# A change to a kernel

A Trainium2 kernel in raw Bass. Each change is traced through the code before it is run; then its result is given, and at the end why.

## The inputs

From the reference program:

~~~python
D_MODEL = 1024
BATCH = 1
SEQ = 1024
DEPTH = 2
N_A = DEPTH // 2
N_B = DEPTH - N_A
HEAD_DIM = 64
N_MAIN_HEADS = 12
D_MAIN = N_MAIN_HEADS * HEAD_DIM
N_MEM_HEADS = 4
D_MEMH = N_MEM_HEADS * HEAD_DIM
D_MIX = D_MAIN + D_MEMH
MEM_LEN = 256
D_DECAY_LORA = 64
D_AAA_LORA = 64
D_GATE_LORA = 160
D_SHIFT = 3 * D_MAIN + D_DECAY_LORA + D_AAA_LORA + D_GATE_LORA
D_IN_A = D_SHIFT + D_MEMH
D_IN_B = 2 * D_MAIN + D_MEMH
D_KV = 2 * D_MAIN + N_MAIN_HEADS
D_FF = 256 * (-(-8 * D_MODEL // (3 * 256)))
BLOCK_Q = 128
RMS_EPS = 1e-6
GN_EPS = 64e-5
ATTN_SCALE = HEAD_DIM ** -0.5
NEG_INF = -1e30
kernel_name = "rwkv7_fox_yoco_memory_hybrid"
_drawn_inputs = setup_inputs
def setup_inputs(seed: int = 0) -> dict:
    key = jax.random.key(seed)
    ks = iter(jax.random.split(key, 40))
    f32 = jnp.float32
    def nrm(shape, scale):
        return jax.random.normal(next(ks), shape, f32) * scale
    def gain(shape):
        return 1.0 + nrm(shape, 0.02)
    d = D_MODEL
    return {
        "x": nrm((BATCH, SEQ, d), 1.0),
        "mem": nrm((BATCH, MEM_LEN, d), 1.0),
        "mix_norm": gain((DEPTH, d)),
        "w_out": nrm((DEPTH, D_MIX, d), 0.5 * D_MIX ** -0.5),
        "mem_norm": gain((DEPTH, d)),
        "w_mem_kv": nrm((DEPTH, d, 2 * D_MEMH), d ** -0.5),
        "mem_q_gain": gain((DEPTH, HEAD_DIM)),
        "mem_k_gain": gain((DEPTH, HEAD_DIM)),
        "ffn_norm": gain((DEPTH, d)),
        "w_gate_up": nrm((DEPTH, d, 2 * D_FF), d ** -0.5),
        "w_down": nrm((DEPTH, D_FF, d), 0.5 * D_FF ** -0.5),
        "a_w_in": nrm((N_A, d, D_IN_A), d ** -0.5),
        "a_mu": jax.random.uniform(next(ks), (N_A, D_SHIFT), f32),
        "a_w0": nrm((N_A, D_MAIN), 0.5),
        "a_w_up": nrm((N_A, D_DECAY_LORA, D_MAIN), 0.1),
        "a_a0": nrm((N_A, D_MAIN), 0.5),
        "a_a_up": nrm((N_A, D_AAA_LORA, D_MAIN), 0.5 * D_AAA_LORA ** -0.5),
        "a_g_up": nrm((N_A, D_GATE_LORA, D_MAIN), D_GATE_LORA ** -0.5),
        "a_k_k": 0.85 + nrm((N_A, D_MAIN), 0.05),
        "a_k_a": 1.0 + nrm((N_A, D_MAIN), 0.05),
        "a_r_k": nrm((N_A, N_MAIN_HEADS, HEAD_DIM), 0.1),
        "a_lnx_g": gain((N_A, D_MAIN)),
        "a_lnx_b": nrm((N_A, D_MAIN), 0.02),
        "kv_norm": gain((d,)),
        "w_kv": nrm((d, D_KV), d ** -0.5),
        "b_f": 2.0 + nrm((N_MAIN_HEADS,), 0.5),
        "k_gain": gain((HEAD_DIM,)),
        "b_w_in": nrm((N_B, d, D_IN_B), d ** -0.5),
        "b_q_gain": gain((N_B, HEAD_DIM)),
    }
def setup_inputs(seed=0):
    import zlib
    import numpy as np
    out = dict(_drawn_inputs(seed))
    spreads = {}
    factors = {'mix_norm': 5.516,
     'mem_norm': 27.988,
     'mem_q_gain': 27.265,
     'mem_k_gain': 28.731,
     'ffn_norm': 20.93,
     'a_k_k': 64.0,
     'a_k_a': 3.89,
     'a_lnx_g': 64.0,
     'a_lnx_b': 64.0,
     'kv_norm': 50.464,
     'k_gain': 155.452,
     'b_q_gain': 51.049,
     'a_w0': 2.811,
     'a_w_up': 3.545,
     'b_f': 9.479}
    for name, (base, spread) in spreads.items():
        noise = np.random.default_rng([zlib.crc32(name.encode()), seed]).standard_normal(out[name].shape)
        drawn = base * np.exp(spread * noise) if base else spread * noise
        out[name] = __import__('jax').numpy.asarray(drawn.astype(out[name].dtype))
    for name, factor in factors.items():
        out[name] = (out[name] * factor).astype(out[name].dtype)
    return out
~~~

## The kernel

This version passes the check below. Parts that the changes do not touch are left out, as marked.

~~~python
from contextlib import ExitStack
from collections import namedtuple
import math
import numpy as np
import concourse.bass as bass
from concourse import mybir
ALU = mybir.AluOpType
ACT = mybir.ActivationFunctionType
F32 = mybir.dt.float32
F32R = mybir.dt.float32r
AX_X = mybir.AxisListType.X
P = 128
D = 1024
KT = D // P
T = 1024
TT = T // P
HALF = 512
M = 256
HD = 64
D_MAIN = 768
PAIRS = D_MAIN // P
MEM_PAIRS = 2
D_FF = 2816
FT = D_FF // P
# ... lines 25 to 28 left out
C = 64
# ... lines 30 to 39 left out
LEVELS = 5
# ... lines 41 to 43 left out
def shape_constants():
# ... lines 45 to 67 left out
    place, at = {}, 0
    for k, v in out.items():
        place[k] = (at, at + v.shape[1])
        at += v.shape[1]
    return np.concatenate(list(out.values()), 1), place
class Program:
# ... lines 74 to 93 left out
        self.vector_link = self.sem("vector_link")
# ... lines 95 to 104 left out
    def linker(self, engine, semaphore):
        done = [0]
        def link(instruction):
            done[0] += 1
            instruction.then_inc(semaphore, 1)
            engine.wait_ge(semaphore, done[0])
        return link
    def sb(self, ctx, name, shape, dt=F32, side="left"):
        return ctx.enter_context(self.nc.sbuf_tensor(name, shape, dt, side=side))
    def strip(self, w, row0, tiles, col0, cols=P):
        return (w[row0:row0 + tiles * P, col0:col0 + cols].rearrange("(k p) c -> p k c", p=P), tiles, cols)
    def list_units(self):
        i = self.ins
        self.strips, self.units, self.block_at = [], [], []
# ... lines 119 to 149 left out
        for l in range(2):
# ... lines 151 to 161 left out
            for f in range(FT):
                gate, up = (self.strip(i["w_gate_up"][l], 0, KT, o + f * P) for o in (0, D_FF))
# ... lines 164 to 175 left out
        for u, _ in self.block_at:
# ... lines 177 to 186 left out
        src, tiles, cols, _ = self.strips[s]
# ... lines 188 to 201 left out
        _, tiles, cols, _ = self.strips[s]
# ... lines 203 to 240 left out
    def early_sums(self, dve, u, parts=(0, 1)):
        unit, before = self.units[u], self.units[u - 1]
        a11, _, s2, s1, _, _, a22 = (self.block_source(unit.first + i) for i in range(7))
# ... lines 244 to 253 left out
        _, _, s2, _, s3, s4, a22 = (self.block_source(unit.first + i) for i in range(7))
# ... lines 255 to 268 left out
    def plain_gemm(self, pe, u, banks, operand, kind="fm", width=T, before_k=None):
# ... lines 270 to 272 left out
        mm = None
        tiles = sum(unit.sizes)
        n = min(width, HALF)
        parts = width // n
# ... lines 277 to 302 left out
    def halves(self, hi, lo, width=T):
# ... lines 304 to 323 left out
            self.ps = ctx.enter_context(nc.psum_tensor("ps", [P, 8, HALF], F32))
# ... lines 325 to 375 left out
    def const(self, name):
        a, b = self.place[name]
        return self.k[:, a:b]
    def mask_ht(self, name):
        return self.const(name).rearrange("p (a b c) -> p a b c", a=1, b=1).broadcast_to([P, 2, 2, C])
    def phase_load(self):
        nc, ins, ps = self.nc, self.ins, self.ps
        with ExitStack() as scope:
# ... lines 384 to 451 left out
            def _(dve):
                link = self.linker(dve, self.vector_link)
# ... lines 454 to 482 left out
                nc.tensor.transpose(ps[:, 4, 0:rows], stage[0:rows, :], self.const("ident")[0:rows, 0:rows]).then_inc(params_turned, 1)
# ... lines 484 to 505 left out
        nc, ps = self.nc, self.ps
# ... lines 507 to 528 left out
        return before if i in (0, 2) else None
# ... lines 530 to 551 left out
    def norm_and_gemm(self, block, name, plan, work, gain):
        nc, ps = self.nc, self.ps
        sq, rms, scaled, evac = (work[n] for n in ("sq", "rms", "scaled", "evac"))
# ... lines 555 to 564 left out
        stored = [sem(f"stored{r}") for r in range(3)]
# ... lines 566 to 577 left out
        before = lambda i, kind: kinds[:i].count(kind)
# ... lines 579 to 773 left out
        def _(act):
            link = self.linker(act, soft)
            self.norm_act(act, gain, sq)
            for i, (kind, c) in enumerate(plan[:taken]):
# ... lines 778 to 812 left out
                if i in heads:
                    act.wait_ge(head_sums, j + 1)
                    nc.scalar.activation(sq[:, j % 2, 0:w], self.bank2(3)[:, 0:w], ACT.Sqrt, scale=1.0 / HD,
                                         bias=self.const("rms_eps")).then_inc(head_root, 1)
# ... lines 817 to 824 left out
        def _(dve):
            link = self.linker(dve, self.vector_link)
# ... lines 827 to 829 left out
            for i, (kind, c) in enumerate(plan[:taken]):
# ... lines 831 to 847 left out
                if i >= 3 and kind not in ("shift", "vt"):
                    dve.wait_ge(stored[i % 3], 16 * (i // 3))
                if kind == "shift":
                    mu = self.param("mu", c) if c < 20 else self.param("mu_last")
                    j = before(i, "shift")
                    nc.vector.tensor_tensor(scaled[:, j % 2, :], u, rms[:], ALU.mult).then_inc(self.psum_free, 1)
                    dve.wait_ge(self.psum_free, i + 1)
                    dve.wait_ge(shifted, j + 1)
                    nc.vector.scalar_tensor_tensor(
                        out=out[:, 1:T], in0=scaled[:, j % 2, 0:T - 1], scalar=mu, in1=out[:, 1:T], op0=ALU.mult, op1=ALU.add).then_inc(formed, 1)
# ... lines 858 to 864 left out
                elif kind == "vt":
# ... lines 866 to 868 left out
                    nc.vector.tensor_tensor(scaled[:, j % 2, :], u, rms[:], ALU.mult).then_inc(self.psum_free, 1)
# ... lines 870 to 927 left out
                        mm = nc.tensor.transpose(ps[:, 6 + t // 4, (t % 4) * P:(t % 4 + 1) * P], scaled[:, j % 2, t * P:(t + 1) * P], self.const("ident"))
# ... lines 929 to 944 left out
    def bank2(self, slot):
        return self.ps[:, 2 * slot:2 * slot + 2, :].rearrange("p b c -> p (b c)")
    def phase_project(self):
        nc, ps, X, st, bh, bl, tokens = self.nc, self.ps, self.X, self.st, self.bh, self.bl, self.tokens
        u0, end = self.first["proj"], self.first["out1"]
        N = len(PROJ_PAIRS)
# ... lines 951 to 974 left out
        with ExitStack() as ctx:
            self.phase_begins("proj")
            sg = self.sem
# ... lines 978 to 981 left out
            snapped, summed, scaled = sg("snapped"), sg("summed"), sg("scaled")
            head_sq, head_sums, head_root, head_rn, head_out = (sg("head_" + n) for n in ("sq", "sums", "root", "rn", "out"))
            v_turned, v_out, gate_out = sg("v_turned"), sg("v_out"), sg("gate_out")
            stored = [[sg(f"stored{r}_{i}") for i in range(2)] for r in range(2)]
# ... lines 986 to 988 left out
            def _(sp):
                def store(p, i):
# ... lines 991 to 998 left out
                    sp.dma_start(two(dst), out(p, i)).then_inc(stored[p % 2][i] if p < N else self.gates_kept, 16)
                def first_operands():
# ... lines 1001 to 1003 left out
                    for r in range(2):
                        for i in range(2):
                            sp.wait_ge(stored[r][i], 16 * len(range(r or 2, max(wanted) + 1, 2)))
# ... lines 1007 to 1027 left out
                for r in range(2):
                    for i in range(2):
                        sp.wait_ge(stored[r][i], 16 * len(range(r or 2, N, 2)))
# ... lines 1031 to 1038 left out
            def _(act):
# ... lines 1040 to 1047 left out
                def square_head(j):
                    p, i = heads[j]
                    act.wait_ge(scaled, scale_no(p, i))
# ... lines 1051 to 1053 left out
                def root_head(j):
                    act.wait_ge(head_sums, j + 1)
                    nc.scalar.activation(head_work(j), ps[:, 6:8, :], ACT.Sqrt, scale=1.0 / HD, bias=self.const("rms_eps")).then_inc(head_root, 1)
                def open_gate(p, i):
                    act.wait_ge(scaled, scale_no(p, i))
# ... lines 1059 to 1080 left out
                nc.scalar.activation(tokens[:, 0, :], tokens[:, 1, :], ACT.Sqrt, scale=1.0 / D, bias=self.const("rms_eps")).then_inc(self.root, 1)
# ... lines 1082 to 1092 left out
                for p in range(1, N + 1):
# ... lines 1094 to 1102 left out
                    if p > 1:
                        act.wait_ge(self.block_done, j + 1)
                        if p > 2:
                            act.wait_ge(stored[p % 2][0], 16 * ((p - 1) // 2))
# ... lines 1107 to 1119 left out
                    if p > 1:
                        act.wait_ge(self.block_done, j + 4)
                        if p > 2:
                            act.wait_ge(stored[p % 2][1], 16 * ((p - 1) // 2))
# ... lines 1124 to 1157 left out
            def _(dve):
# ... lines 1159 to 1166 left out
                def scale(p, i):
# ... lines 1168 to 1173 left out
                    tt(out(p, i), out(p, i), rms, ALU.mult).then_inc(scaled, 1)
# ... lines 1175 to 1205 left out
                nc.vector.tensor_copy(tokens[:, 0, :], ps[:, 6, 0:TT]).then_inc(sums_joined, 1)
                dve.wait_ge(sums_joined, 1)
                tt(tokens[:, 1, :], tokens[:, 0, :], ps[:, 6, TT:2 * TT], ALU.add).then_inc(sums_joined, 1)
# ... lines 1209 to 1252 left out
            def _(pe):
# ... lines 1254 to 1270 left out
                def column_sums(at, semaphore):
                    for t in range(TT):
                        tokens_at = slice(t * P, (t + 1) * P)
                        parts = (acc[:, tokens_at], square[:, tokens_at], kept_flat[t // 4][:, (t % 4) * P:(t % 4 + 1) * P])
# ... lines 1275 to 1297 left out
                def turn_values(p):
                    pe.wait_ge(scaled, scale_no(p, 1))
# ... lines 1300 to 1342 left out
    def phase_rwkv(self):
        nc, ins, ps = self.nc, self.ins, self.ps
        STEPS = T // 256
        S = PAIRS * STEPS
        NC = T // C
        with ExitStack() as ctx:
# ... lines 1349 to 1380 left out
            mem_in, gates_in = sem("mem_in"), sem("gates_in")
# ... lines 1382 to 1401 left out
            last = len(self.a_plan) - 1
# ... lines 1403 to 1405 left out
            ident = self.const("ident")
# ... lines 1407 to 1414 left out
            place = lambda s, l: (s + 1) % STEPS * LEVELS + l - 1
# ... lines 1416 to 1433 left out
            def _(sp):
# ... lines 1435 to 1455 left out
                sp.wait_ge(mem_in, 3 * 16 * MEM_PAIRS)
            @block.tensor
            def _(pe):
                mmul = nc.tensor.matmul
                def side_product(bank, parts, semaphore):
# ... lines 1461 to 1528 left out
                def norm_spread(p, j):
                    pe.wait_ge(gn_rn, p + 1)
                    last = p == PAIRS - 1
# ... lines 1532 to 1537 left out
                    spread_half(j, 6 + j if last else 7, small_gn[:, 1, :]).then_inc(gn_bc, 1)
# ... lines 1539 to 1703 left out
            def _(act):
# ... lines 1705 to 1810 left out
                nc.scalar.activation(y[:, 1, :], y[:, 0, :], ACT.Copy, scale=self.param("one_minus_mu", strip)).then_inc(strip_kept, 1)
# ... lines 1812 to 1830 left out
            def _(pool):
                def roots(buffer, done):
                    nc.gpsimd.tensor_tensor(buffer[:, 1, :], buffer[:, 0, :], self.const("minus_half"), ALU.pow).then_inc(done, 1)
                link = self.linker(pool, pool_link)
# ... lines 1835 to 1894 left out
            def _(dve):
                link = self.linker(dve, self.vector_link)
                tt, stt, ts = nc.vector.tensor_tensor, nc.vector.scalar_tensor_tensor, nc.vector.tensor_scalar
                def prepare(p, stage, j=0):
# ... lines 1899 to 1909 left out
                    elif stage == "k":
                        dve.wait_ge(rate_done, p + 1)
                        dve.wait_ge(kk_used, 2 * p + 2)
                        link(tt(kp, kp, tmp[:], ALU.mult))
# ... lines 1914 to 1916 left out
                    elif stage == "b_decay":
                        dve.wait_ge(cum_ready, p + 1)
                        dve.wait_ge(rate_done, p + 1)
                        link(tt(ap, ap, cum[:], ALU.mult))
# ... lines 1921 to 1937 left out
                def group_norm(p, stage, j=0):
# ... lines 1939 to 1945 left out
                    elif stage == "bonus":
                        dve.wait_ge(gn_formed, 2 * p + 2)
                        link(tt(yp, yp, bonus[:, p % 3, :], ALU.add))
# ... lines 1949 to 1951 left out
                def side_work(s, l):
                    w, r = window(s), place(s, l)
# ... lines 1954 to 2001 left out
                def tail(o, i):
                    p, q = o // STEPS, o % STEPS
                    four = lambda x: x.rearrange("p (t b) c -> p b t c", t=2)
                    if i == "gh":
# ... lines 2006 to 2008 left out
                        decay = kept(p)[:, 4 * q:4 * q + 4].rearrange("p (t b c) -> p b t c", t=2, c=1).broadcast_to([P, 2, 2, C])
                        tt(four(hmat[:]), pair_banks(4, 4 * C, 0), decay, ALU.mult).then_inc(gh_ready, 1)
# ... lines 2011 to 2037 left out
                dve.wait_ge(self.block_done, self.done(self.first["in_a"] + last))
                tt(y[:, 0, :], self.bank2(strip_bank), self.mix_rms[:], ALU.mult).then_inc(strip_scaled, 1)
                piece(0, 4)
                nc.vector.memset(dec[:, :, 0:1], 1.0)
                link(nc.vector.memset(runs[:], 1.0))
                link(nc.vector.memset(chunks(runs[:])[:, :, 0:1], 0.0))
                dve.wait_ge(strip_kept, 1)
                stt(out=y[:, 1, 1:T], in0=y[:, 0, 0:T - 1], scalar=self.param("mu", strip), in1=y[:, 1, 1:T],
# ... lines 2046 to 2069 left out
                            piece(s + 1, 3)
                        side_work(s, l)
                        if s + 1 < S and l in (1, 5):
                            piece(s + 1, {1: 2, 5: 4}[l])
                        if o >= 0 and l >= 3:
                            tail(o, {3: 0, 4: 2, 5: "y"}[l])
                group_norm(PAIRS - 1, "ms")
                for j in range(2):
                    group_norm(PAIRS - 1, "scale", j)
                group_norm(PAIRS - 1, "bonus")
                group_norm(PAIRS - 1, "out")
        self.phase_over()
    def spread(self, cols, slot, tiles=TT):
        nc, ps = self.nc, self.ps
        for t in range(tiles):
            for h in range(2):
                mm = nc.tensor.matmul(ps[h * HD:(h + 1) * HD, 2 * slot + t // 4, (t % 4) * P:(t % 4 + 1) * P],
                                      cols[:, 2 * t + h:2 * t + h + 1].broadcast_to([P, HD]), self.const("ident"), start=True, stop=True)
        return mm
    def fox_operands(self, b):
        flat = lambda x: x.rearrange("p a c -> p (a c)").bitcast(F32)
        bh = self.bh
        return (flat(bh[:, 3 * b, 0:2, :]), flat(bh[:, 3 * b, 2:4, :]), flat(bh[:, 3 * b + 1, 0:2, :]), flat(bh[:, 3 * b + 1, 2:4, :]),
                bh[:, 3 * b + 2, :, :].rearrange("p (h a) c -> p h (a c)", h=2).bitcast(F32))
    def phase_fox(self):
        nc, ps = self.nc, self.ps
        with ExitStack() as ctx:
            sb = lambda n, shape: self.sb(ctx, f"fox_{n}", shape)
            self.phase_begins("fox")
# ... lines 2099 to 2111 stand in the diff
            units = [(p, t) for p in range(PAIRS) for t in (7, 3, 6, 2, 5, 1, 4, 0)]
            N = len(units)
# ... lines 2114 to 2119 stand in the diff
            def _(sp):
                for p in range(1, PAIRS):
                    b = p % 2
                    if p >= 2:
                        sp.wait_ge(stored, 2 * (p - 1))
                    if p == 2:
                        sp.wait_ge(self.gates_kept, 2 * 16)
                    sp.dma_start(q[b], self.u_dram[p]).then_inc(qk_in, 16)
                    sp.dma_start(k[b], self.kv_dram[p]).then_inc(qk_in, 16)
                    sp.dma_start(decay[b], self.c_dram[2 * p:2 * p + 2, :].partition_broadcast(P)).then_inc(rest_in, 16)
                    sp.dma_start(v[b].rearrange("p a c -> p (a c)"), self.kv_dram[6 + p]).then_inc(rest_in, 16)
                    sp.dma_start(gate[b], self.u_dram[6 + p]).then_inc(rest_in, 16)
                    if p == 1:
                        for s in self.late_loads:
                            self.load_strip(sp, s)
                    sp.wait_ge(qk_in, 32 * p)
                    sp.wait_ge(rest_in, 48 * p)
                self.fetch_mem(sp, 1, 12, mem_in)
# ... lines 2138 to 2152 stand in the diff
                def scores(n):
                    p, t = units[n]
# ... lines 2155 to 2167 stand in the diff
                    if n % TT == 0:
                        rest_wait(pe, p)
                    pe.wait_ge(copied_d, turns(n + 1))
                    pe.wait_ge(copied_a, turns(n + 1))
                    if n % 4 == 0:
# ... lines 2173 to 2192 stand in the diff
                            pe.wait_ge(copied_d, turns(n))
                        else:
                            pe.wait_ge(copied_a, turns(n))
                        for j in range(t + 1):
                            mm = nc.tensor.transpose(ps[:, 4 + h, j * P:(j + 1) * P], prob[:, n % 2, h, j * P:(j + 1) * P], self.const("ident"))
                        mm.then_inc((turned_d, turned_a)[h], 1)
                def spread_shares(g):
                    pe.wait_ge(shared, g + 1)
                    for u in range(8):
                        mm = mmul(ps[hs[u % 2], 7, u // 2 * P:(u // 2 + 1) * P], share[:, g % 2, u:u + 1].broadcast_to([P, HD]),
                                  self.const("ident"), start=True, stop=True)
                    mm.then_inc(spread, 1)
                for i in range(N + 2):
                    if i < N:
                        scores(i)
                    if 1 <= i <= N:
# ... lines 2209 to 2218 stand in the diff
                def turned_copy(n, h):
                    t = units[n][1]
# ... lines 2221 to 2228 stand in the diff
                for i in range(N + 1):
                    for h in range(2):
                        if i >= 1:
# ... lines 2232 to 2298 stand in the diff
        name = f"mem{layer}"
        with ExitStack() as ctx:
            sb = lambda n, shape: self.sb(ctx, f"{name}_{n}", shape)
            self.phase_begins(name)
            sg = self.sem
            MT = M // P
            q, k, v = self.X[:, PAIRS:KT, :], self.mem_k, self.mem_v
            prob, prob_t = sb("prob", [P, 3, 2, M]), sb("prob_t", [P, 2, 2 * MT, P])
            least = sb("least", [P, 2, 2])
            total, share = sb("total", [P, 2, 8]), sb("share", [P, 2, 8])
            scale = sb("scale", [P, 2, HALF])
            scored, lowest, exped = sg("scored"), sg("lowest"), sg("exped")
            turned, copied = sg("turned"), sg("copied")
            shared, spread, scaled, summed, stored = sg("shared"), sg("spread"), sg("scaled"), sg("summed"), sg("stored")
            block = ctx.enter_context(nc.Block())
            refill = range(self.block_upto, self.first_block(self.first["out0"]) + 6) if layer == 0 else range(0)
            loads = self.loads_after(refill.stop) if layer == 0 else []
            units = [(p, t) for p in range(MEM_PAIRS) for t in range(TT)]
            N = len(units)
            hs = (slice(0, HD), slice(HD, P))
            scores = lambda n: ps[:, n % 2 * 2:n % 2 * 2 + 2, 0:M]
            turns = lambda n: ps[:, 4 + n % 2, :]
            outs, shares = ps[:, 6, :], ps[:, 7, :]
            @block.sync
            def _(sp):
                for s in loads:
                    self.load_strip(sp, s)
            @block.gpsimd
            def _(pool):
# ... lines 2328 to 2330 left out
            def _(pe):
                mmul = nc.tensor.matmul
                def score(n):
                    p, t = units[n]
                    if n >= 2:
                        pe.wait_ge(exped, n - 1)
                    for h in range(2):
                        mm = mmul(scores(n)[:, h, :], q[hs[h], p, t * P:(t + 1) * P], k[hs[h], p, :], start=True, stop=True)
                    mm.then_inc(scored, 1)
                def turn(n):
                    pe.wait_ge(exped, n + 1)
                    if n >= 2:
                        pe.wait_ge(copied, n - 1)
                    for h in range(2):
                        for j in range(MT):
                            at = MT * h + j
                            mm = nc.tensor.transpose(turns(n)[:, at * P:(at + 1) * P], prob[:, n % 3, h, j * P:(j + 1) * P], self.const("ident"))
                    mm.then_inc(turned, 1)
                def values(n):
# ... lines 2350 to 2352 left out
                    if n % 4 == 0 and g >= 1:
                        pe.wait_ge(stored, g)
                    for j in range(MT):
                        for h in range(2):
                            mm = mmul(outs[hs[h], n % 4 * P:(n % 4 + 1) * P], v[:, p, j, hs[h]], prob_t[:, n % 2, MT * h + j, :],
# ... lines 2358 to 2360 left out
                def spread_shares(g):
                    pe.wait_ge(shared, g + 1)
                    if g >= 1:
                        pe.wait_ge(scaled, g)
                    for u in range(8):
                        mm = mmul(shares[hs[u % 2], u // 2 * P:(u // 2 + 1) * P], share[:, g % 2, u:u + 1].broadcast_to([P, HD]),
                                  self.const("ident"), start=True, stop=True)
                    mm.then_inc(spread, 1)
                for i in range(N + 2):
                    if i < N:
                        score(i)
                    if 1 <= i <= N:
                        turn(i - 1)
                        if i % 4 == 0:
                            spread_shares(i // 4 - 1)
# ... lines 2376 to 2378 left out
            def _(act):
                for i in range(N + 2):
                    n = i
                    if n < N:
                        act.wait_ge(lowest, n + 1)
# ... lines 2384 to 2387 left out
                        for h in range(2):
                            u = 2 * (n % 4) + h
                            last = nc.scalar.activation(prob[:, n % 3, h, :], scores(n)[:, h, :], ACT.Exp, bias=least[:, n % 2, h:h + 1], scale=-1.0,
                                                        accum_out=total[:, n // 4 % 2, u:u + 1])
                        last.then_inc(exped, 1)
                    if i % 4 == 0 and i >= 4:
                        g = i // 4 - 1
                        act.wait_ge(spread, g + 1)
                        if g >= 2:
                            act.wait_ge(stored, g - 1)
                        nc.scalar.activation(scale[:, g % 2, :], shares, ACT.Copy).then_inc(scaled, 1)
                    if i % 2 == 0 and 2 <= i < 2 + 2 * PAIRS:
                        c = i // 2 - 1
                        nc.scalar.activation(self.hh[:, c, :], self.X[:, c, :], ACT.Copy).then_inc(self.h_hi, 1)
            @block.vector
            def _(dve):
                for i in range(N + 2):
                    n = i
                    if n < N:
                        dve.wait_ge(scored, n + 1)
                        if n >= 2:
                            dve.wait_ge(exped, n - 1)
                        nc.vector.tensor_reduce(least[:, n % 2, :], scores(n), AX_X, ALU.min).then_inc(lowest, 1)
                    n = i - 1
                    if 0 <= n < N and n % 4 == 3:
                        g = n // 4
                        dve.wait_ge(exped, n + 1)
                        if g >= 2:
                            dve.wait_ge(spread, g - 1)
                        nc.vector.reciprocal(share[:, g % 2, :], total[:, g % 2, :]).then_inc(shared, 1)
                    if 0 <= n < N:
                        dve.wait_ge(turned, n + 1)
                        nc.vector.tensor_copy(prob_t[:, n % 2].rearrange("p a c -> p (a c)"), turns(n)).then_inc(copied, 1)
# ... lines 2421 to 2424 left out
                    if i % 4 == 1 and i >= 5:
# ... lines 2426 to 2428 left out
                        dve.wait_ge(scaled, g + 1)
                        nc.vector.tensor_tensor(self.X[:, PAIRS + p, (t - 3) * P:(t + 1) * P], outs, scale[:, g % 2, :], ALU.mult).then_inc(stored, 1)
# ... lines 2431 to 2433 left out
    def phase_out_and_ffn(self, l, scope, kept_scope):
        nc, ps = self.nc, self.ps
        self.st = self.sb(scope, f"stage{l}", [P, HK, HALF])
        acc = self.st[:, 0:2, :].rearrange("p a c -> p (a c)")
        s0 = self.first[f"out{l}"]
        with ExitStack() as ctx:
            self.alloc_h(ctx, f"o{l}")
            sq = self.sb(ctx, f"sq_o{l}", [P, 2, T])
# ... lines 2442 to 2464 left out
            def _(act):
                for k in range(PAIRS, KT):
                    nc.scalar.activation(self.hh[:, k, :], self.X[:, k, :], ACT.Copy).then_inc(self.h_hi, 1)
                for k in range(KT - 1):
# ... lines 2469 to 2473 left out
                    nc.scalar.activation(self.X[:, k, :], self.X[:, k, :], ACT.Copy, scale=self.param(f"ffn_norm{l}", k))
            @block.vector
            def _(dve):
# ... lines 2477 to 2480 left out
                for i in range(KT):
                    dve.wait_ge(self.block_done, self.done(s0 + i))
                    nc.vector.tensor_tensor(self.X[:, i, :], self.X[:, i, :], self.bank2(i % 3), ALU.add).then_inc(self.psum_free, 1)
# ... lines 2484 to 2498 left out
    def phase_ffn(self, l, acc, scope, kept_scope):
        nc, ps, X, st = self.nc, self.ps, self.X, self.st
# ... lines 2501 to 2506 left out
        with ExitStack() as ctx:
            self.bh = self.sb(kept_scope, f"b_hi{l}", [P, 7, HK, HALF], F32R, "right" if l == 0 else "left")
# ... lines 2509 to 2512 left out
            sg = self.sem
            rms_spread, t_formed, t_hi, t_lo = sg("rms_spread"), sg("t_formed"), sg("t_hi"), sg("t_lo")
            snapped, summed, scaled, silu_done = sg("snapped"), sg("summed"), sg("scaled"), sg("silu")
# ... lines 2516 to 2524 left out
            gate = lambda f: X[:, 4 + 2 * (f % 2):6 + 2 * (f % 2), H2]
# ... lines 2526 to 2653 left out
            def _(act):
# ... lines 2655 to 2660 left out
                def silu(f):
                    act.wait_ge(scaled, f + 1)
                    nc.scalar.activation(gate(f), gate(f), ACT.Silu).then_inc(silu_done, 1)
# ... lines 2664 to 2672 left out
                for k in range(KT):
                    if k == 2:
                        nc.scalar.activation(staged(1), X[:, KT - 1, :], ACT.Square).then_inc(self.squared, 1)
                    if k == KT - 1:
                        act.wait_ge(self.strip_kept, 16 * (l + 1))
                        act.wait_ge(self.squared, 1)
                        nc.scalar.activation(X[:, k, :], X[:, k, :], ACT.Copy, scale=self.param(f"ffn_norm{l}", k)).then_inc(self.squared, 1)
# ... lines 2680 to 2682 left out
                nc.scalar.activation(tokens[:, 0, :], ps[:, 6, 0:TT], ACT.Sqrt, scale=1.0 / D, bias=self.const("rms_eps")).then_inc(self.root, 1)
# ... lines 2684 to 2688 left out
                copy(gate(0), ps[:, 0:2, :]).then_inc(snapped, 1)
# ... lines 2690 to 2699 left out
                for f in range(1, FT):
# ... lines 2701 to 2710 left out
                    copy(gate(f)[:, 0, :], ps[:, b, :]).then_inc(snapped, 1)
# ... lines 2712 to 2715 left out
                    copy(gate(f)[:, 1, :], ps[:, b, :]).then_inc(snapped, 1)
# ... lines 2717 to 2772 left out
            def _(dve):
# ... lines 2774 to 2778 left out
                def scale_gate(f):
# ... lines 2780 to 2784 left out
                    tt(gate(f), gate(f), rms, ALU.mult).then_inc(scaled, 1)
                def scale_up(f):
# ... lines 2787 to 2790 left out
                    tt(up(f), up(f), gate(f), ALU.mult).then_inc(act_full, 1)
# ... lines 2792 to 2870 left out
                for f in range(1, FT):
                    j, b = first(f), base(f + 1)
                    last = f == FT - 1
# ... lines 2874 to 2878 left out
                    tt(gate(f)[:, 0, :], gate(f)[:, 0, :], ps[:, b + 2, :], ALU.add).then_inc(summed, 1)
# ... lines 2880 to 2890 left out
                    tt(gate(f)[:, 1, :], gate(f)[:, 1, :], ps[:, b + 1, :], ALU.add).then_inc(summed, 1)
# ... lines 2892 to 3047 left out
    def phase_store(self):
        nc, ps = self.nc, self.ps
        with ExitStack() as ctx:
# ... lines 3051 to 3065 left out
            def _(dve):
                link = self.linker(dve, self.vector_link)
                for t in range(0, TT, 2):
                    dve.wait_ge(turned, t + 1)
                    nc.vector.tensor_copy(xo[:, t, :], self.bank2(t % 4)).then_inc(even_out, 1)
            @block.scalar
            def _(act):
                for t in range(1, TT, 2):
                    act.wait_ge(turned, t + 1)
                    nc.scalar.activation(xo[:, t, :], self.bank2(t % 4), ACT.Copy).then_inc(odd_out, 1)
            @block.sync
            def _(sp):
# ... lines 3078 to 3080 left out
                sp.wait_ge(out_stored, 16 * TT)
# ... lines 3082 to 3084 left out
def kernel(**inputs):
# ... lines 3086 to 3088 left out
    consts, place = shape_constants()
# ... lines 3090 to 3096 left out
    program.place = place
# ... lines 3098 to 3100 left out
~~~

## The check

Each version is built for the chip and then run in the instruction-level simulator with its race detector on. The run must end, and the outputs must be finite and agree with the reference within bounds. A version can fail by a data race, a semaphore race, a deadlock, NaN or inf, wrong values, a read of memory that it has not written, or a refusal by the build. The simulator fills memory that was never written with NaN and refuses most reads of bytes that still belong to an earlier tile.

## Change 1, to the kernel above

~~~diff
--- before.py
+++ after.py
@@ -2099,13 +2099,14 @@
             sg = self.sem
             q, k, v, gate, decay = zip(*(self.fox_operands(b) for b in range(2)))
             v = [x.rearrange("p (a c) -> p a c", a=TT) for x in v]
-            decay_masked = sb("decay_masked", [P, 2, 2, T])
+            future = sb("future", [P, HALF])
+            decay_masked = sb("decay_masked", [P, 3, 2, HALF])
             prob, prob_t = sb("prob", [P, 2, 2, T]), sb("prob_t", [P, 2, 2, TT, P])
             least = sb("least", [P, 2, 2, 2])
             total, share = sb("total", [P, 2, 8]), sb("share", [P, 2, 8])
             scale = sb("scale", [P, 2, HALF])
-            qk_in, rest_in, masked, mem_in = sg("qk_in"), sg("rest_in"), sg("masked"), sg("mem_in")
-            scored, lowest, exped = sg("scored"), sg("lowest"), sg("exped")
+            qk_in, rest_in, masked, mem_in, future_link = sg("qk_in"), sg("rest_in"), sg("masked"), sg("mem_in"), sg("future_link")
+            scored, reduced, exped = sg("scored"), sg("reduced"), sg("exped")
             turned_d, turned_a, copied_d, copied_a = sg("turned_d"), sg("turned_a"), sg("copied_d"), sg("copied_a")
             shared, spread, scaled, summed, stored = sg("shared"), sg("spread"), sg("scaled"), sg("summed"), sg("stored")
             block = ctx.enter_context(nc.Block())
@@ -2114,6 +2115,16 @@
             hs = (slice(0, HD), slice(HD, P))
             wide = lambda n: units[n][1] >= 4
             turns = lambda n: sum(2 if wide(m) else 1 for m in range(n))
+            by_dve = lambda n: {7: 4, 6: 3, 5: 2, 4: 2}[units[n][1]]
+            parts = [(n, a) for n in range(N) for a in range(2 if wide(n) else 1)]
+            part_at = {x: i for i, x in enumerate(parts)}
+            last_part = lambda n: 1 if wide(n) else 0
+            part_keys = lambda n, a: (a * HALF, min((units[n][1] + 1) * P, (a + 1) * HALF))
+            part_bank = lambda n, a, h: ps[:, 2 * h + part_at[n, a] % 2, 0:part_keys(n, a)[1] - part_keys(n, a)[0]]
+            reductions = {x: i + 1 for i, x in enumerate((n, h, a) for n in range(N) for h in range(2) for a in range(2 if wide(n) else 1))}
+            place = lambda n: 3 - n % 4
+            four_tiles = lambda x, n: x.rearrange("p (b s c) -> p s b c", b=2, c=P)[:, 2 * (1 - n // 4 % 2):2 * (1 - n // 4 % 2) + 2]
+            as_tiles = lambda x: x.rearrange("p (s b c) -> p s b c", b=2, c=P)
             def rest_wait(engine, p):
                 engine.wait_ge(rest_in if p else self.fox_rest, 48 * max(p, 1))
             @block.sync
@@ -2138,15 +2149,18 @@
                 sp.wait_ge(mem_in, 3 * 16 * MEM_PAIRS)
             @block.gpsimd
             def _(pool):
-                future = self.const("future")
-                for p in range(PAIRS):
-                    rest_wait(pool, p)
-                    if p >= 2:
-                        pool.wait_ge(lowest, 2 * TT * (p - 1))
-                    for _, t in units[TT * p:TT * (p + 1)]:
-                        at = slice(t * P, (t + 1) * P)
-                        for h in range(2):
-                            nc.gpsimd.tensor_tensor(decay_masked[:, p % 2, h, at], decay[p % 2][:, h, at], future, ALU.add).then_inc(masked, 1)
+                link = self.linker(pool, future_link)
+                nc.gpsimd.memset(future[:, 0:HALF - P], 0.0)
+                link(nc.gpsimd.tensor_copy(future[:, HALF - P:HALF], self.const("future")))
+                for n, (p, t) in enumerate(units):
+                    if n % TT == 0:
+                        rest_wait(pool, p)
+                    lo, hi = part_keys(n, last_part(n))
+                    for h in range(2):
+                        if n >= 3:
+                            pool.wait_ge(reduced, reductions[n - 3, h, last_part(n - 3)])
+                        nc.gpsimd.tensor_tensor(decay_masked[:, n % 3, h, 0:hi - lo], decay[p % 2][:, h, lo:hi],
+                                                future[:, HALF - (hi - lo):HALF], ALU.add).then_inc(masked, 1)
             @block.tensor
             def _(pe):
                 mmul = nc.tensor.matmul
@@ -2155,13 +2169,14 @@
                     b = p % 2
                     if n % TT == 0:
                         pe.wait_ge(qk_in if p else self.fox_first, 32 * max(p, 1))
-                    nk = (t + 1) * P
-                    pe.wait_ge(lowest, 2 * n)
-                    for c in range(0, nk, HALF):
-                        w = min(HALF, nk - c)
+                    for a in range(last_part(n) + 1):
+                        lo, hi = part_keys(n, a)
+                        if part_at[n, a] >= 2:
+                            m, c = parts[part_at[n, a] - 2]
+                            pe.wait_ge(reduced, reductions[m, 1, c])
                         for h in range(2):
-                            mm = mmul(ps[:, 2 * h + c // HALF, 0:w], q[b][hs[h], t * P:(t + 1) * P], k[b][hs[h], c:c + w], start=True, stop=True)
-                    mm.then_inc(scored, 1)
+                            mm = mmul(part_bank(n, a, h), q[b][hs[h], t * P:(t + 1) * P], k[b][hs[h], lo:hi], start=True, stop=True)
+                        mm.then_inc(scored, 1)
                 def values(n):
                     p, t = units[n]
                     b = p % 2
@@ -2173,20 +2188,21 @@
                         pe.wait_ge(stored, n // 4)
                     for j in range(t + 1):
                         for h in range(2):
-                            mm = mmul(ps[hs[h], 6, n % 4 * P:(n % 4 + 1) * P], v[b][:, j, hs[h]], prob_t[:, n % 2, h, j, :], start=(j == 0), stop=(j == t))
+                            mm = mmul(ps[hs[h], 6, place(n) * P:(place(n) + 1) * P], v[b][:, j, hs[h]], prob_t[:, n % 2, h, j, :], start=(j == 0), stop=(j == t))
                     if n % 4 == 3:
                         mm.then_inc(summed, 1)
                 def turn(n, h):
                     p, t = units[n]
                     pe.wait_ge(exped, 2 * n + h + 1)
                     if wide(n):
+                        d = by_dve(n)
                         pe.wait_ge(copied_d, turns(n) + h)
-                        for j in range(4):
+                        for j in range(d):
                             mm = nc.tensor.transpose(ps[:, 4, j * P:(j + 1) * P], prob[:, n % 2, h, j * P:(j + 1) * P], self.const("ident"))
                         mm.then_inc(turned_d, 1)
                         pe.wait_ge(copied_a, turns(n) + h)
-                        for j in range(4, t + 1):
-                            mm = nc.tensor.transpose(ps[:, 5, (j - 4) * P:(j - 3) * P], prob[:, n % 2, h, j * P:(j + 1) * P], self.const("ident"))
+                        for j in range(d, t + 1):
+                            mm = nc.tensor.transpose(ps[:, 5, (j - d) * P:(j - d + 1) * P], prob[:, n % 2, h, j * P:(j + 1) * P], self.const("ident"))
                         mm.then_inc(turned_a, 1)
                     else:
                         if h == 0:
@@ -2209,10 +2225,10 @@
                         turn(i - 1, 0)
                     if i >= 2:
                         values(i - 2)
+                        if i % 4 == 1:
+                            spread_shares(i // 4 - 1)
                     if 1 <= i <= N:
                         turn(i - 1, 1)
-                        if i % 4 == 0:
-                            spread_shares(i // 4 - 1)
             @block.scalar
             def _(act):
                 flat = lambda x: x.rearrange("p a c -> p (a c)")
@@ -2221,8 +2237,9 @@
                     if h == 0 and n >= 2:
                         act.wait_ge(copied_a, turns(n - 1))
                     if wide(n):
+                        d = by_dve(n)
                         act.wait_ge(turned_a, turns(n) + h + 1)
-                        nc.scalar.activation(flat(prob_t[:, n % 2, h, 4:t + 1, :]), ps[:, 5, 0:(t - 3) * P], ACT.Copy).then_inc(copied_a, 1)
+                        nc.scalar.activation(flat(prob_t[:, n % 2, h, d:t + 1, :]), ps[:, 5, 0:(t + 1 - d) * P], ACT.Copy).then_inc(copied_a, 1)
                     elif h == 1:
                         act.wait_ge(turned_a, turns(n) + 1)
                         nc.scalar.activation(flat(prob_t[:, n % 2, h, 0:t + 1, :]), ps[:, 5, 0:(t + 1) * P], ACT.Copy).then_inc(copied_a, 1)
@@ -2232,67 +2249,70 @@
                             turned_copy(i - 1, h)
                         if i < N:
                             n, nk = i, (units[i][1] + 1) * P
-                            act.wait_ge(lowest, 2 * n + h + 1)
+                            act.wait_ge(reduced, reductions[n, h, last_part(n)])
                             if n >= 8 and n % 4 == 0 and h == 0:
                                 act.wait_ge(shared, n // 4 - 1)
-                            u = 2 * (n % 4) + h
+                            u = 2 * place(n) + h
                             nc.scalar.activation(prob[:, n % 2, h, 0:nk], prob[:, n % 2, h, 0:nk], ACT.Exp, bias=least[:, n % 2, h, 1:2], scale=-1.0,
                                                  accum_out=total[:, n // 4 % 2, u:u + 1]).then_inc(exped, 1)
             @block.vector
             def _(dve):
-                link = self.linker(dve, self.vector_link)
                 flat = lambda x: x.rearrange("p a c -> p (a c)")
-                for i in range(N + 3):
-                    n = i - 2
-                    if 0 <= n < N and n % 4 == 3:
-                        p, t = units[n]
-                        dve.wait_ge(spread, n // 4 + 1)
-                        for m in range(4):
-                            last = nc.vector.tensor_tensor(scale[:, n // 4 % 2, m * P:(m + 1) * P], ps[:, 7, m * P:(m + 1) * P],
-                                                           gate[p % 2][:, units[n - 3 + m][1] * P:(units[n - 3 + m][1] + 1) * P], ALU.mult)
-                        last.then_inc(scaled, 1)
-                    n = i
-                    if n < N:
-                        p, t = units[n]
-                        nk = (t + 1) * P
-                        dve.wait_ge(masked, 2 * (n + 1))
-                        dve.wait_ge(scored, n + 1)
-                        if n >= 2:
+                def reduce(n, h):
+                    p, t = units[n]
+                    if n % TT == 0 and h == 0:
+                        rest_wait(dve, p)
+                    for a in range(last_part(n) + 1):
+                        lo, hi = part_keys(n, a)
+                        last = a == last_part(n)
+                        dve.wait_ge(scored, part_at[n, a] + 1)
+                        if a == 0 and h == 0 and n >= 2:
                             dve.wait_ge(turned_d, turns(n - 1))
                             dve.wait_ge(turned_a, turns(n - 1))
-                    for h in range(2):
-                        if n < N:
-                            s = self.bank2(h)
-                            if t:
-                                link(nc.vector.tensor_tensor_reduce(
-                                    out=prob[:, n % 2, h, 0:nk - P], in0=s[:, 0:nk - P], in1=decay[p % 2][:, h, 0:nk - P], scale=1.0, scalar=3e38,
-                                    op0=ALU.add, op1=ALU.min, accum_out=least[:, n % 2, h, 0:1]))
-                            nc.vector.tensor_tensor_reduce(
-                                out=prob[:, n % 2, h, nk - P:nk], in0=s[:, nk - P:nk], in1=decay_masked[:, p % 2, h, nk - P:nk], scale=1.0,
-                                scalar=least[:, n % 2, h, 0:1] if t else 3e38, op0=ALU.add, op1=ALU.min,
-                                accum_out=least[:, n % 2, h, 1:2]).then_inc(lowest, 1)
-                        m = n - 1
-                        if 0 <= m < N:
-                            tm = units[m][1]
-                            if wide(m):
-                                dve.wait_ge(turned_d, turns(m) + h + 1)
-                                nc.vector.tensor_copy(flat(prob_t[:, m % 2, h, 0:4, :]), ps[:, 4, :]).then_inc(copied_d, 1)
-                            elif h == 0:
-                                dve.wait_ge(turned_d, turns(m) + 1)
-                                nc.vector.tensor_copy(flat(prob_t[:, m % 2, h, 0:tm + 1, :]), ps[:, 4, 0:(tm + 1) * P]).then_inc(copied_d, 1)
-                    n = i - 1
-                    if 0 <= n < N and n % 4 == 3:
+                        if last:
+                            dve.wait_ge(masked, 2 * n + h + 1)
+                        if a:
+                            dve.wait_ge(reduced, reductions[n, h, 0])
+                        nc.vector.tensor_tensor_reduce(
+                            out=prob[:, n % 2, h, lo:hi], in0=part_bank(n, a, h),
+                            in1=decay_masked[:, n % 3, h, 0:hi - lo] if last else decay[p % 2][:, h, lo:hi], scale=1.0,
+                            scalar=least[:, n % 2, h, 0:1] if a else 3e38, op0=ALU.add, op1=ALU.min,
+                            accum_out=least[:, n % 2, h, 1:2] if last else least[:, n % 2, h, 0:1]).then_inc(reduced, 1)
+                def turned_copy(m, h):
+                    tm = units[m][1]
+                    if wide(m):
+                        d = by_dve(m)
+                        dve.wait_ge(turned_d, turns(m) + h + 1)
+                        nc.vector.tensor_copy(flat(prob_t[:, m % 2, h, 0:d, :]), ps[:, 4, 0:d * P]).then_inc(copied_d, 1)
+                    elif h == 0:
+                        dve.wait_ge(turned_d, turns(m) + 1)
+                        nc.vector.tensor_copy(flat(prob_t[:, m % 2, h, 0:tm + 1, :]), ps[:, 4, 0:(tm + 1) * P]).then_inc(copied_d, 1)
+                def ends_four(n):
+                    return 0 <= n < N and n % 4 == 3
+                for i in range(N + 2):
+                    if i < N:
+                        reduce(i, 0)
+                    if ends_four(i - 1):
+                        n = i - 1
                         dve.wait_ge(exped, 2 * n + 2)
                         nc.vector.reciprocal(share[:, n // 4 % 2, :], total[:, n // 4 % 2, :]).then_inc(shared, 1)
-                    n = i - 2
-                    if 0 <= n < N and n % 4 == 3:
-                        p, t = units[n]
+                    if 1 <= i <= N:
+                        turned_copy(i - 1, 0)
+                    if i < N:
+                        reduce(i, 1)
+                    if ends_four(i - 2):
+                        n = i - 2
+                        p = units[n][0]
+                        dve.wait_ge(spread, n // 4 + 1)
+                        nc.vector.tensor_tensor(as_tiles(scale[:, n // 4 % 2, :]), as_tiles(ps[:, 7, :]), four_tiles(gate[p % 2], n), ALU.mult).then_inc(scaled, 1)
+                    if 1 <= i <= N:
+                        turned_copy(i - 1, 1)
+                    if ends_four(i - 2):
+                        n = i - 2
+                        p = units[n][0]
                         dve.wait_ge(summed, n // 4 + 1)
                         dve.wait_ge(scaled, n // 4 + 1)
-                        for m in range(4):
-                            last = nc.vector.tensor_tensor(self.X[:, p, units[n - 3 + m][1] * P:(units[n - 3 + m][1] + 1) * P], ps[:, 6, m * P:(m + 1) * P],
-                                                           scale[:, n // 4 % 2, m * P:(m + 1) * P], ALU.mult)
-                        last.then_inc(stored, 1)
+                        nc.vector.tensor_tensor(four_tiles(self.X[:, p, :], n), as_tiles(ps[:, 6, :]), as_tiles(scale[:, n // 4 % 2, :]), ALU.mult).then_inc(stored, 1)
         self.phase_over()
     def phase_mem_attention(self, layer):
         nc, ps = self.nc, self.ps
~~~

### Trace

1. The diff, in order.
 - Buffers: `future` [P,512] is new; `decay_masked` goes from [P,2,2,1024] to [P,3,2,512]. Semaphore `lowest` becomes `reduced`, and `future_link` is new.
 - Helpers: `by_dve`, `parts`, `part_at`, `part_bank` (banks 0 to 3), `reductions`, `place`, `four_tiles`, `as_tiles`.
 - Pool: one add per (unit, head) over the last part, on three slots.
 - PE: scores per part into rotating banks; `values` writes column `place(n)` of bank 6; `turn` splits at `by_dve`; `spread_shares` moves to i % 4 == 1.
 - ACT: split copies, a wait on `reduced`, column u from `place`.
 - DVE: reductions by part, wide scale and store instructions, a new order, N + 2 trips.

2. Counts. Units per pair are t = 7,3,6,2,5,1,4,0, so N = 48. Even n is wide and has two parts; odd n has one. `parts` gives (0,0)=0, (0,1)=1, (1,0)=2, (2,0)=3, (2,1)=4, (3,0)=5. `reductions` gives (0,0,0)=1, (0,0,1)=2, (0,1,0)=3, (0,1,1)=4, (1,0,0)=5, (1,1,0)=6, (2,0,0)=7. DVE issues h=0 parts, then h=1 parts, unit by unit, so its increments follow that numbering. All come from DVE, a strict FIFO queue.

3. Score banks. Part index parity selects bank 0 or 1 for h=0, and 2 or 3 for h=1. Part 2 waits for `reductions[0,1,0]`=3: the h=1 read of part 0 is done, and h=0 (value 1) came earlier. Part 3, (2,0), reuses part 1's banks and waits for 4. Part 4, (2,1), waits for 6. Could PE write a bank while DVE reads it? The other outstanding part sits in the other parity, so no. `scored` is incremented once per part, on the h=1 matmul; the Trainium skill's TensorE page says matmuls complete in program order, so h=0 has landed too. DVE waits `part_at + 1`, which agrees.

4. Deadlock question: does PE `scores(i)` need something DVE does only after PE acts later? `scores(2)` part (2,0) needs 4, that is reduce(0,1); part (2,1) needs 6, reduce(1,1). PE has by then run trip 1: scores(1), turn(0,0), turn(0,1). DVE order in trip 1: reduce(1,0), turned_copy(0,0), reduce(1,1), turned_copy(0,1). turned_copy(0,0) needs turned_d ≥ 1, from turn(0,0), which needs exped 1, from ACT after reduced ≥ 2. This closes. turn(0,1) needs copied_d ≥ 1, from turned_copy(0,0). Good. scores(1) needs 3: reduce(0,1) is in DVE trip 0.

5. DVE `reduce(2,0)` waits turned_d and turned_a ≥ turns(1)=2, the transposes of unit 0, issued in PE trip 1. No later PE action is needed. `prob[:, n%2]` is thus free. At n=3, turns(2)=3 covers unit 1, whose transposes are in PE trip 2. For the narrow unit, the h=0 piece on bank 4 and h=1 on bank 5 give one increment each, so turned_a ≥ 3 is right. In trip 3 DVE's reduce(3,0) needs scores(3) before that: part 5 waits for `parts[3]`=(2,0), `reductions[2,1,0]`=9, reduce(2,1) in DVE trip 2, which is preceded by turned_copy(1,0), needing turn(1,0) in PE trip 2. Fine.

6. End of four: n=3. PE trip 4: scores(4), turn(3,0), values(2), turn(3,1). Trip 5: scores(5), turn(4,0), values(3), spread_shares(0), turn(4,1). DVE trip 4: reduce(4,0), then `exped` ≥ 8, reciprocal, turned_copy(3,0), reduce(4,1), turned_copy(3,1). ACT reaches exped 8 in its trip 3, whose waits are copies of unit 2 and reductions[3]. Good. DVE trip 5: reduce(5,0), turned_copy(4,0), reduce(5,1), wait spread ≥ 1, scale, turned_copy(4,1), summed ≥ 1, store. spread_shares(0) precedes turn(4,1) in PE and needs shared 1, from DVE trip 4. turn(4,0) needs exped 9. values(3) needs copied counts of turns(4)=6: turned_copy(3,1) is a no-op on a narrow unit, and the copy came at h=0; ACT's narrow copy is at its trip 4, h=1. scores(6) is in PE trip 6, after turn(4,1). turn(4,1) needs copied_d ≥ turns(4)+1, from turned_copy(4,0), before the scale. No cycle appears. Last trips: N+2=50, with i=49 handling n=47; PE range(N+2) also reaches i=49, where 49 % 4 = 1 gives spread_shares(11). Group 0 is at i=5 (5//4-1=0). i=1 is excluded by i >= 2.

7. Bank 6 and 7 reuse. values(4) at n%4==0 waits `stored` ≥ 1, in PE trip 6; DVE's store is in trip 5 after turned_copy(4,1), which needs turn(4,1), PE trip 5. Good. `spread_shares(g)` rewrites bank 7 and waits only `shared` ≥ g+1; is the scale read of group g-1 ordered? PE had waited stored ≥ g at values(4g), earlier, and that store followed the wait on `scaled`. Closed. `stored` increments once per group, with sp waiting 2(p-1), two groups per pair: unchanged meaning.

8. `total` and `share`. ACT u = 2·place(n)+h, group slot n//4%2. Reciprocal reads all 8 after four units. ACT rewrites slot at n=8 after `shared` ≥ 1, waits n//4-1 = 1. `share[g%2]` at g=2 is rewritten in DVE trip 12; spread(0) was waited for in DVE trip 5. Spread column u//2 = place, matching bank 6 columns. Is the reciprocal reading `total` while ACT writes the other slot? Disjoint bytes.

9. Tile order: first group n%8 = 0..3, t = 7,3,6,2, place 3,2,1,0, so columns hold 2,6,3,7. `four_tiles` splits T as (b=2, s=4, c): t = 4b+s, permuted s,b; n//4%2=0 selects s 2:4: order (s2,b0)=2, 6, 3, 7. Match. Second group: t=5,1,4,0, columns 0,4,1,5; s 0:2 gives 0,4,1,5. Match. `as_tiles` splits 512 into s=2,b=2,c. The shapes are [P,2,2,128] on all operands, and one PSUM input with one SBUF input is legal under the PSUM page.

10. Masking. `future` holds zeros in 0:384 and the triangular mask in 384:512. The last part of width w uses `future[:, 512-w:512]`, so the last 128 columns are masked. For t=7 a=1: lo 512, hi 1024. For t=4: lo 512, hi 640, w 128. For t=0: w 128. Correct. Pool link: the memset has no wait of its own but the same core handles the same partitions, and link waits on the later copy; the first reader is a later Pool add on the same partitions. Does the linked copy order the memset? They share Pool, whose queue is strict FIFO, and per the GPSIMD page each core takes instruction N+1 only after its own share of N, with same-partition data here. A checker might still demand a semaphore for the memset: `nc.gpsimd.memset(future[:, 0:HALF - P], 0.0)` carries none. Yet the wait on the copy's completion, after the FIFO, implies the memset's completion in order. The rwkv phase has the same shape at `nc.vector.memset(dec...)` followed by a linked one, an in-order engine with the later wait covering both. Closed.

11. `decay_masked` slot n%3: Pool waits `reductions[n-3,h,last]` before overwriting; DVE waits masked ≥ 2n+h+1. Pool's read of `decay[p%2]`: sp refills on stored ≥ 2(p-1), when every reduction of the earlier pair has passed, and each last-part reduction waited on Pool's masked add. DVE reads decay directly for a=0; it now waits `rest_wait(dve, p)` itself. Gate is read by the scale before `stored`; DVE had waited rest by then. X is written as before.

12. Accumulation chain. With a=1, `scalar=least[...,0:1]` was written by a=0; `dve.wait_ge(reduced, reductions[n,h,0])` is before it. For narrow units the last part writes 1:2 with 3e38. ACT bias reads 1:2. `least[n%2]` rewrite at n+2 versus ACT's Exp of n: the DVE wait on turned(n) implies exped. Good for h=0 and h=1.

13. Transposes. by_dve 7:4, 6:3, 5:2, 4:2; the remainder is 4, 4, 4, 3 tiles, at most 512 columns of bank 5. ACT copies (t+1-d)·128, DVE d·128. prob_t tile positions d:t+1 agree with prob columns. prob_t[n%2] reuse by DVE: the earlier version had no visible explicit DVE wait on values; turned_copy(m,0) waits turned_d for unit m. PE trip m+1 has turn(m,0) before values(m-1), and values(m-2) in trip m, before turn(m,0). In order, so the turned increment covers it. For ACT on a wide unit the same turned_a serves. ACT's `copied_a` wait at n ≥ 2 is self-ordering, now on smaller ranges.

14. Unit handover with changed splits: prob_t slot 0, tile 3 of unit 0 is written by DVE, of unit 2 (d=3) by ACT. ACT's write waits turned_a, after PE's values(0); values(0) had waited for DVE's copies (the wait lines around it are partly elided, but the narrow and wide counts come from `turns`). ACT's write therefore follows the DVE write through PE. DVE's share shrinks within a pair, then grows at n=8, tile 3 last written by ACT at n=6 and values(6) read it first. Closed.

15. Space: decay_masked goes from 16384 to 12288 bytes per partition, plus 2048 for `future`: it shrinks by 2048. `self.vector_link` is no longer linked here; each phase's linker restarts from zero counts, so fewer uses are harmless.

16. Weighing. The riskiest access is the rotating score banks, closed by `pe.wait_ge(reduced, reductions[m, 1, c])`; next the permuted tiles, which agree on hand check. `pe.wait_ge(scored)` style counts agree at the ends: 72 parts, 144 reductions. Semaphore count rises by one. No fault was reached; the forecast is a pass.

Verdict before the run: it passes the check (chance of passing: 82 in 100).

### Result

The version passed the check. It also gave the right result on a Trainium2 chip.

## Why change 1 passed

A near version failed with a data race:

~~~text
RaceCondition: Single-core race (core 0)
READ(b_hi0) without proper synchronization with prior op WRITE(b_hi0) that updates fox_rest_in to 16, but this READ only waited on fox_rest_in >= 0 since its last clear or decrement (12 increments before that are not counted). The prior op is SDMA packets on HWDGE queue of SP (qSPDynamicHW) engines 0,1,2,3,4,5,6,7,8,9,10,11,12,13,14,15 (#377 on engine 0).
Prior Instruction I-23971 :  SP DMACopy out=[dt.float32@b_hi0_set+10240:[[14336, 128], [1, 2048]]] in=[dt.float32@c_dram_set+2048:[[0, 128], [1, 2048]]] queue=qSPDynamicHW mode=Copy oob_is_err=True cce_op=AluOpType.bypass single_packet=False ant_dge_precooked=True  update:S[fox_rest_in]+=16
[cut]
~~~

From that version to this one:

~~~diff
--- before.py
+++ after.py
@@ -2261,4 +2261,6 @@
                 def reduce(n, h):
                     p, t = units[n]
+                    if n % TT == 0 and h == 0:
+                        rest_wait(dve, p)
                     for a in range(last_part(n) + 1):
                         lo, hi = part_keys(n, a)
~~~

The place where the near version breaks is DVE's read of `decay` at the start of a pair. In the kernel before the change, DVE waited `dve.wait_ge(masked, 2 * (n + 1))` before any reduction of a unit, and Pool had run `rest_wait(pool, p)` before the adds that increment `masked`, so that wait also ordered the `decay` loads. Now the `masked` wait stands under `if last:`, while the a = 0 part of a wide unit reads `decay[p % 2][:, h, lo:hi]` directly. Every pair opens with t = 7, which is wide, so its first read has no `masked` wait of its own pair in front of it. `rest_wait(dve, p)`, under `n % TT == 0 and h == 0`, closes this.

The near version lacks just those two lines. Its message names a write to `b_hi0` that brings `fox_rest_in` to 16, and a read that waited only for 0. The destination offset 10240 is 5 × 2048, block 3b + 2 for b = 1, and the source offset 2048 is row 2 of `c_dram`: the p = 1 `decay` load. The reader is not printed; likely it is `reduce(8, 0)`, a = 0. The passing version waits there for `rest_in` 48. That this read had to be ordered after the load comes from the message; that the full count shows the load's data landed is the DMA page's full-count rule.

The trace in hindsight. The forecast was right. Step 11 decided it: "DVE reads decay directly for a=0; it now waits `rest_wait(dve, p)` itself" is the line whose absence failed in the near version, though step 16 ranks the score banks as riskier. Step 13 is false in "now on smaller ranges": ACT's share goes from 4, 3, 2, 1 tiles to 4, 4, 4, 3 for t = 7, 6, 5, 4. Step 14 is false in "partly elided": the waits in `values`, `pe.wait_ge(copied_d, turns(n + 1))` and `pe.wait_ge(copied_a, turns(n + 1))`, are printed, and they support its conclusion. Step 15's "restarts from zero counts" rests on an unprinted semaphore reset. Step 16 names `pe.wait_ge(scored)`, but it is DVE that waits on `scored`. The pass settles the doubt about the unlinked memset in step 10 for the checker, and the chip run gave the right result.

To carry over. When a change moves a wait under a condition or to a later part, list every buffer it ordered through another engine, and check that the earliest remaining read, here of a DMA-loaded operand, has a wait of its own.
